# A change to a kernel

A Trainium2 kernel in raw Bass. Each change is traced through the code before it is run; then its result is given, and at the end why.

## The inputs

From the reference program:

~~~python
D_MODEL = 1024
BATCH = 1
SEQ = 2048
DEPTH = 1
DEC_BATCH = 8
DEC_SEQ = 8
PAST_LEN = 16384
PAGE_SIZE = 128
MIX_WIDTH = D_MODEL
POOL_WIDTH = MIX_WIDTH // 2
SSM_WIDTH = MIX_WIDTH - POOL_WIDTH
POOL_WINDOWS = (2, 4, 8, 16)
N_POOL_GROUPS = len(POOL_WINDOWS)
POOL_GROUP = POOL_WIDTH // N_POOL_GROUPS
POOL_BUF = max(POOL_WINDOWS) - 1
SSM_GROUP = 16
N_SSM_GROUPS = SSM_WIDTH // SSM_GROUP
SSM_STATE = 64
DT_MIN = 1e-3
DT_MAX = 1e-1
N_EXPERT_GROUPS = 4
EXPERTS_PER_GROUP = 4
N_EXPERTS = N_EXPERT_GROUPS * EXPERTS_PER_GROUP
EXPERT_TOP_K = 2
EXPERT_HIDDEN = 256
N_MOD = 6
EPS = 1e-6
kernel_name = 'hybrid_pool_s5_hmoe_adaln_step'
~~~

The reference program's inputs, by name, type and shape:

~~~text
x_prompt: float32 [1, 2048, 1024]
x_sample: float32 [8, 8, 1024]
c_prompt: float32 [1, 1024]
c_sample: float32 [8, 1024]
state_pool: float32 [1, 8, 15, 512]
state_ssm_re: float32 [1, 8, 32, 64]
state_ssm_im: float32 [1, 8, 32, 64]
w_ada: float32 [1, 1024, 6144]
b_ada: float32 [1, 6144]
norm1_g: float32 [1, 1024]
w_in: float32 [1, 1024, 1024]
pool_w: float32 [1, 4, 128, 128]
pool_scale: float32 [1, 512]
ssm_a_re: float32 [1, 32, 64]
ssm_a_im: float32 [1, 32, 64]
ssm_log_dt: float32 [1, 32]
ssm_b_re: float32 [1, 32, 64, 16]
ssm_b_im: float32 [1, 32, 64, 16]
ssm_c_re: float32 [1, 32, 16, 64]
ssm_c_im: float32 [1, 32, 16, 64]
ssm_d: float32 [1, 32, 16]
glu_w: float32 [1, 512, 512]
glu_b: float32 [1, 512]
w_out: float32 [1, 1024, 1024]
norm2_g: float32 [1, 1024]
router_w1: float32 [1, 1024, 4]
router_b1: float32 [1, 4]
router_w2: float32 [1, 4, 1024, 4]
router_b2: float32 [1, 4, 4]
exp_w_gate: float32 [1, 16, 1024, 256]
exp_w_up: float32 [1, 16, 1024, 256]
exp_w_down: float32 [1, 16, 256, 1024]
final_norm_g: float32 [1024]
~~~

## The kernel

This version passes the check below. Parts that the changes do not touch are left out, as marked.

~~~python
from contextlib import ExitStack
import numpy as np
import concourse.bass as bass
from concourse import mybir
F32 = mybir.dt.float32
F32R = mybir.dt.float32r
I32 = mybir.dt.int32
BF16 = mybir.dt.bfloat16
ALU = mybir.AluOpType
ACT = mybir.ActivationFunctionType
AX_X = mybir.AxisListType.X
P = 128
D = 1024
KD = D // P
HALF = D // 2
QH = HALF // P
TP = 2048
NSEQ = 8
# ... lines 19 to 22 left out
BLK = 512
NBLK = TP // BLK
TPB = BLK // P
STEP = 8
# ... lines 27 to 29 left out
G = 32
GH = 16
NS = 64
PAIRS = G // 2
# ... lines 34 to 41 left out
CR = 32
MAXT = (2 * TOK + NE * (P - 1)) // P // 2 * 2
class Chain:
    def __init__(self, eng, sem):
        self.eng, self.sem, self.base, self.n = eng, sem, 0, 0
    def link(self, ins):
        self.n += 1
        ins.then_inc(self.sem, 1)
        self.eng.wait_ge(self.sem, self.base + self.n)
class Core:
# ... lines 52 to 56 left out
    def sb(self, stack, name, shape, dt=F32):
        size = 2 if dt == BF16 else 4
        for n in shape[1:]:
            size *= n
        at, full = self.top, f"{self.stage}_{name}"
        self.top = at + (size + 31) // 32 * 32
        assert self.top <= SBUF_BYTES, (full, self.top)
        stack.callback(self.release, at)
        self.where[name] = at
        return self.nc.alloc_sbuf_tensor_at(full, shape, dt, offset=at)
    def over(self, name, shape, base, dt=F32, skip=0):
        return self.nc.alloc_sbuf_tensor_at(f"{self.stage}_{name}", shape, dt, offset=self.where[base] + skip)
# ... lines 69 to 104 left out
CP = 2
NCK = PAIRS // CP
CHUNKS_PER_BLOCK = NCK // NBLK
ADA2_W = D
ADA2_N = 4 * D // ADA2_W
CW = ADA2_W // 4
def front(k, a, T, u_pool, u_ssm, mod_d, mix_d, vb_d, cl_d, kk_d):
# ... lines 112 to 114 left out
    with ExitStack() as st:
        cT = k.sb(st, "cT", [P, KD, CR])
        w_hi = k.sb(st, "w_hi", [P, KD, D], F32R)
        w_lo = k.sb(st, "w_lo", [P, KD, D], F32R)
# ... lines 119 to 121 left out
        raw1 = [k.over(f"raw1_{i}", [P, 2 * D], ("hT_hi", "hT_hi", "hT_lo", "hT_lo")[i], skip=i % 2 * (HP // 2))
                for i in range(4)]
        wraw = [k.over(f"wraw_{h}", [P, KD, BLK], ("hT_hi", "hT_lo")[h], skip=HP) for h in range(2)]
        xraw = k.sb(st, "xraw", [P, TPB, D])
        hf = k.sb(st, "hf", [P, 2, BLK])
        c_sb = k.over("c_sb", [ROWS, D], "hf")
        ust = k.sb(st, "ust", [P, 2, BLK])
# ... lines 129 to 135 stand in the diff
        CL = k.sb(st, "CLst", [P, 2, CP, (STEP + 1) * GH])
        zu = k.sb(st, "zu", [P, 2, BUF + BLK])
        zw = k.sb(st, "zw", [P, 2, BUF + BLK])
        b1 = k.over("b1", [P, BLK], "zw")
        pooled = k.sb(st, "pooled", [P, BLK])
        arow = k.over("arow", [PAIRS, 3, P], "pooled")
        dtrow = k.over("dtrow", [PAIRS, 4], "pooled", skip=3 * P * 4)
# ... lines 143 to 145 left out
        b2 = k.sb(st, "b2", [P, 2, CW])
        modA = k.sb(st, "modA", [P, BLK])
# ... lines 148 to 155 stand in the diff
        n1col = k.sb(st, "n1col", [P, KD])
        pscale = k.sb(st, "pscale", [P, QH])
# ... lines 158 to 164 left out
        psX = k.ps(st, "psX", [P, 2, BLK])
        psC = k.ps(st, "psC", [P, BLK])
        names = ("c_in", "tab_in", "c3_in", "b3_in", "d3_in", "pw_in", "small_in", "b2_in0", "b2_in1",
# ... lines 168 to 174 stand in the diff
        raw2_in = [k.sem(f"fr_raw2_in{i}") for i in range(2)]
        w_in = [k.sem(f"fr_w_in{i}") for i in range(2)]
        ust_out = [k.sem(f"fr_ust_out{i}") for i in range(2)]
        tst_out = [k.sem(f"fr_tst_out{i}") for i in range(2)]
        x_s = a["x_sample"].rearrange("b t d -> (b t) d")
        NA = KD
# ... lines 181 to 187 stand in the diff
            return FILL0 + 2 * c + 1
        def t_steps(m):
            return (2 * (m - 3), 2 * (m - 3) + 1) if 3 <= m <= 6 else ()
        with nc.Block() as block:
            @block.sync
            def _(sp):
# ... lines 194 to 196 left out
                sp.dma_start(c_sb[1:ROWS, :], a["c_sample"]).then_inc(s["c_in"], 16)
# ... lines 198 to 203 stand in the diff
                    sp.dma_start(raw1[t % 4][:], ada[t, :, 0:2 * D]).then_inc(raw1_in[t % 4], 16)
                for t in range(4):
                    ada_first(t)
                for c in range(4):
                    sp.dma_start(b1[CR * c:CR * c + CR, :], a["b_ada"][:, c * BLK:(c + 1) * BLK].broadcast_to([CR, BLK])
                                 ).then_inc(s["small_in"], 16)
                sp.dma_start(n1col[:], a["norm1_g"][0].rearrange("(k p) -> p k", p=P),
                             allow_slow_non_contiguous=True).then_inc(s["small_in"], 16)
                sp.dma_start(xraw[:], a["x_prompt"][0, 0:BLK, :].rearrange("(j p) d -> p j d", p=P)
# ... lines 213 to 230 stand in the diff
                    if n >= 2:
                        sp.wait_ge(s["ada2_mm"], n - 1)
                    sp.dma_start(raw2[:, n % 2, :], ada[t, :, c0:c0 + ADA2_W]).then_inc(raw2_in[n % 2], 16)
                def bias_second(j):
                    if j >= 2:
                        sp.wait_ge(s["a2_ev"], j - 1)
                    for c in range(4):
                        c0 = 2 * D + j * ADA2_W + c * CW
                        sp.dma_start(b2[CR * c:CR * c + CR, j % 2, :], a["b_ada"][:, c0:c0 + CW].broadcast_to([CR, CW])
                                     ).then_inc(s[f"b2_in{j % 2}"], 16)
                def mod_store(j):
                    sp.wait_ge(s["a2_ev"], j + 1)
                    for c in range(4):
                        c0 = 2 * D + j * ADA2_W + c * CW
                        sp.dma_start(mod_d[:, c0:c0 + CW], modrow[CR * c:CR * c + ROWS, j % 2, :]).then_inc(s[f"mod_out{j % 2}"], 16)
                def vb_store(c):
                    f = vb_fill(c)
                    sp.wait_ge(s["x_evac"], f + 1)
                    sp.dma_start(vb_d[:, :, c * CP:(c + 1) * CP, :],
                                 tst[:, f % 2, :].rearrange("p (i k n) -> p i k n", i=2, k=CP)).then_inc(tst_out[f % 2], 16)
# ... lines 251 to 258 stand in the diff
                def pool_store(b, q):
                    sp.wait_ge(s["p_evac"], 4 * b + q + 1)
                    sp.dma_start(mix_d[q * P:(q + 1) * P, b * BLK:(b + 1) * BLK], pst[:]).then_inc(s["p_out"], 16)
                def x_load(b):
# ... lines 263 to 266 left out
                    else:
# ... lines 268 to 274 stand in the diff
                for b in range(NBLK):
                    for m in range(KD):
                        sp.wait_ge(s["u_evac"], 8 * b + m + 1)
                        if m >= QH:
                            c0 = NSEQ + b * (BLK // STEP)
                            sp.dma_start(u_ssm[(m - QH) * P:(m - QH + 1) * P, :, c0:c0 + BLK // STEP],
# ... lines 281 to 302 left out
                sp.wait_ge(s["tail_ok"], 1 + QH * NBLK)
                sp.dma_start(u_pool[:, 0:BUF].rearrange("(q p) j -> p q j", p=P), tail[:]).then_inc(s["tail_out"], 16)
                mod_store(ADA2_N - 1)
                kk_store(NCK - 1)
# ... lines 307 to 315 left out
                sp.wait_ge(s["cl_out"], 16 * NCK)
# ... lines 317 to 323 stand in the diff
            def _(pool):
# ... lines 325 to 330 stand in the diff
                pool.iota(cnt_i[:], [[1, 16]], base=1, channel_multiplier=0).then_inc(s["cnt_i_ok"], 1)
                pool.memset(tail[:], 0.0).then_inc(s["tail_ok"], 1)
                pool.wait_ge(s["tail_ok"], 1)
                for b in range(NBLK):
                    for q, w in enumerate(WINDOWS):
# ... lines 336 to 339 left out
                        pool.tensor_copy(tail[:, q, :], u[:, BLK:BLK + BUF]).then_inc(s["tail_ok"], 1)
# ... lines 341 to 348 left out
                        if b == 0:
                            if q == 0:
                                pool.wait_ge(s["cnt_ok"], 1)
                            h = BUF + 16
                            pool.tensor_tensor(zc[:, BUF:h], zc[:, BUF:h], cnt[:, q, :], ALU.mult).then_inc(s["pool_step"], 1)
# ... lines 354 to 357 left out
                        pool.wait_ge(s["tail_ok"], n + 2)
# ... lines 359 to 361 left out
            def _(pe):
                idt = k.ident
# ... lines 364 to 380 left out
                def turn(b, t, rows, tiles):
# ... lines 382 to 385 left out
                    for j in range(tiles):
                        mm = pe.transpose(psT[:, t % 2, j * P:j * P + rows], xraw[0:rows, j, t * P:(t + 1) * P],
                                          idt[0:rows, 0:rows])
                    mm.then_inc(s["t_done"], 1)
                def product(b, m):
# ... lines 391 to 396 left out
                    for t in range(KD):
                        mm = matmul3(pe, psM[:, m % 2, :], w_hi[:, t, m * P:(m + 1) * P], w_lo[:, t, m * P:(m + 1) * P],
                                     hT_hi[:, b % 2, t, :], hT_lo[:, b % 2, t, :], t == 0, t == KD - 1)
                    mm.then_inc(s["mm_done"], 1)
                def fill(f):
                    if f >= 2:
                        pe.wait_ge(s["x_evac"], f - 1)
                    return psX[:, f % 2, :]
                def vb_turn(c):
                    x = fill(vb_fill(c))
                    pe.wait_ge(s["wb_ready"], c + 1)
                    for i in range(2):
                        for j in range(CP):
                            mm = pe.transpose(x[:, (i * CP + j) * P:(i * CP + j + 1) * P], WB[:, i, j, :], idt[:])
                    mm.then_inc(s["x_fill"], 1)
# ... lines 412 to 426 stand in the diff
                        pe.wait_ge(s["pw_in"], 32)
# ... lines 428 to 434 left out
                for t in range(KD):
                    mm = pe.transpose(psC[:, t * ROWS:(t + 1) * ROWS], cs[:, t * P:(t + 1) * P], idt[0:ROWS, 0:ROWS])
# ... lines 437 to 440 left out
                pe.wait_ge(s["dt_row"], 1)
# ... lines 442 to 447 stand in the diff
                    turn(0, t, P, TPB)
                pe.wait_ge(s["mod_sb"], 1)
                for q in range(4):
                    mm = pe.transpose(psC[:, q * P:(q + 1) * P], modA[:, q * P:(q + 1) * P], idt[:])
# ... lines 452 to 463 stand in the diff
                        ada_second(8 * b + m)
                        if m in VB_AT:
                            vb_turn(2 * b + VB_AT[m])
                        if m in POOL_AT:
                            pooled_product(b, POOL_AT[m])
                        if m in KK_AT:
                            kk_product(2 * b + KK_AT[m])
# ... lines 471 to 477 left out
                for n in range(2):
                    c = slice(n * BLK, (n + 1) * BLK)
                    for t in range(KD):
                        mm = matmul3(pe, psM[0:TS, n, :], hT_hi[:, NBLK % 2, t, 0:TS], hT_lo[:, NBLK % 2, t, 0:TS],
                                     w_hi[:, t, c], w_lo[:, t, c], t == 0, t == KD - 1)
# ... lines 483 to 489 left out
            def _(act):
                def norm(b, rows, tiles):
                    act.wait_ge(s["x_in"], 16 * b + 16)
                    for j in range(tiles):
                        if 4 * b + j:
                            act.wait_ge(s["sq"], 4 * b + j)
                        act.activation(junk[0:rows, :], xraw[0:rows, j, :], ACT.Square, accum_out=ss[0:rows, j:j + 1]
                                       ).then_inc(s["sq"], 1)
                    act.wait_ge(s["ms"], b + 1)
                    act.activation(ss[0:rows, 2 * TPB:2 * TPB + tiles], ss[0:rows, TPB:TPB + tiles],
# ... lines 500 to 506 left out
                def evac(b, m):
                    act.wait_ge(s["mm_done"], 8 * b + m + 1)
                    if m < QH:
                        if 4 * b + m >= 2:
                            act.wait_ge(s["pooled_ok"], 4 * b + m - 1)
                        act.copy(zu[:, m % 2, BUF:], psM[:, m % 2, :]).then_inc(s["u_evac"], 1)
                    else:
                        if 2 * b + (m - QH) // 2:
# ... lines 515 to 525 stand in the diff
                    if n:
                        act.wait_ge(s["p_out"], 16 * n)
                    else:
                        act.wait_ge(s["pw_in"], 32)
                    act.activation(pst[:], psC[:], ACT.Copy, scale=pscale[:, q:q + 1]).then_inc(s["p_evac"], 1)
                act.wait_ge(s["c_in"], 32)
# ... lines 532 to 537 stand in the diff
                norm(0, P, TPB)
                act.wait_ge(s["modt_sb"], 4)
                for t in range(KD):
                    modulate(0, t)
                for h in range(2):
                    act.wait_ge(w_in[h], 16)
# ... lines 544 to 552 stand in the diff
                        if m == 1:
                            if b + 1 < NBLK:
                                norm(b + 1, P, TPB)
# ... lines 556 to 570 stand in the diff
                act.wait_ge(ust_out[0], 16 * 2 * NBLK)
                act.copy(ust[:, 0, 0:QH * TS], psT[:, 0, 0:QH * TS]).then_inc(s["u_evac"], 1)
                act.wait_ge(ust_out[1], 16 * 2 * NBLK)
                act.copy(ust[:, 1, 0:QH * TS].rearrange("p (m s c) -> p m s c", m=QH, s=STEP),
# ... lines 575 to 577 left out
            def _(dve):
# ... lines 579 to 630 left out
                def more_powers():
                    m = 1
                    while m < STEP:
                        bc = [PW[:, i, m:m + 1, :].broadcast_to([P, m, PAIRS]) for i in range(2)]
# ... lines 635 to 647 left out
                    tt(S[14], S[14], S[15], ALU.add)
                    ch.link(tt(S[16], S[16], S[17], ALU.subtract))
# ... lines 650 to 662 stand in the diff
                        dve.wait_ge(s["x_fill"], vb_fill(c - 1) + 1)
                    n = CP * STEP * GH
                    t = [t4[:, j, 0:n].rearrange("p (k t h) -> p k t h", k=CP, h=GH) for j in range(4)]
                    pb = [PW[:, i, 0:STEP, ks].rearrange("p t k -> p k t").unsqueeze(3).broadcast_to([P, CP, STEP, GH])
                          for i in range(2)]
                    bb = [Bb[:, i, ks].unsqueeze(2).broadcast_to([P, CP, STEP, GH]) for i in range(2)]
                    wo = [WB[:, i].rearrange("p k (t h) -> p k t h", h=GH) for i in range(2)]
                    cmul(wo[0], wo[1], pb[0], pb[1], bb[0], bb[1], t)
                    dve.sem_inc(s["wb_ready"], 1)
                def cl_chunk(c):
                    ks = slice(c * CP, (c + 1) * CP)
                    if c:
# ... lines 675 to 681 stand in the diff
                    cb = [C[:, i, ks].unsqueeze(2).broadcast_to([P, CP, STEP + 1, GH]) for i in range(2)]
                    co = [CL[:, i].rearrange("p k (t h) -> p k t h", h=GH) for i in range(2)]
                    cmul(co[0], co[1], pb[0], pb[1], cb[0], cb[1], t, neg_i=True)
                    dve.sem_inc(s["cl_ready"], 1)
# ... lines 686 to 693 stand in the diff
                        dst = (ph[:, j, 0, :], ph[:, j, 1, :])
                        cmul(dst[0], dst[1], src[0], src[1], src[0], src[1], S[16:20])
                        unit(dst[0], dst[1], S[16], S[17])
                def normalise(b, rows, tiles):
                    dve.wait_ge(s["sq"], 4 * b + tiles)
                    ts(ss[0:rows, TPB:TPB + tiles], ss[0:rows, 0:tiles], 1.0 / D, EPS, ALU.mult, ALU.add
                       ).then_inc(s["ms"], 1)
                    dve.wait_ge(s["rt"], b + 1)
                    dve.reciprocal(ss[0:rows, 3 * TPB:3 * TPB + tiles],
                                   ss[0:rows, 2 * TPB:2 * TPB + tiles]).then_inc(s["rstd"], 1)
                    dve.wait_ge(s["rstd"], b + 1)
                    for j in range(tiles):
                        ins = ts(xraw[0:rows, j, :], xraw[0:rows, j, :], ss[0:rows, 3 * TPB + j:3 * TPB + j + 1], None,
                                 ALU.mult)
                    ins.then_inc(s["xn_done"], 1)
                def split(b, t, w):
                    dve.wait_ge(s["hf_done"], 8 * b + t + 1)
                    hi, lo = hT_hi[:, b % 2, t, 0:w], hT_lo[:, b % 2, t, 0:w]
                    dve.tensor_copy(hi, hf[:, t % 2, 0:w]).then_inc(s["hi_done"], 1)
# ... lines 713 to 718 stand in the diff
                        tt(w_lo[:, 2 * j:2 * j + 2, c], wraw[h][:, 2 * j:2 * j + 2, :],
                           w_hi[:, 2 * j:2 * j + 2, c].bitcast(F32), ALU.subtract).then_inc(s["w_l"], 1)
                def mod_row(j):
                    dve.wait_ge(s["ada2_mm"], KD * (j + 1))
                    dve.wait_ge(s[f"b2_in{j % 2}"], 64 * (j // 2 + 1))
                    if j >= 2:
                        dve.wait_ge(s[f"mod_out{j % 2}"], 64 * (j // 2))
# ... lines 726 to 732 stand in the diff
                exp(dtrow[:, 2:4], dtrow[:, 0:2], [sm[0:PAIRS, j, 0:2] for j in (20, 21, 22)],
                    sm[0:PAIRS, 23, 0:2].bitcast(I32))
                dve.tensor_copy(arow[:, 2, :].rearrange("k (g p) -> k g p", g=2),
                                dtrow[:, 2:4].unsqueeze(2).broadcast_to([PAIRS, 2, NS])).then_inc(s["dt_row"], 1)
                dve.wait_ge(s["cnt_i_ok"], 1)
                ch.link(dve.tensor_copy(cnt[:, QH, :], cnt_i[:]))
                for q, w in enumerate(WINDOWS):
                    ins = ts(cnt[:, q, :], cnt[:, QH, :], float(w), None, ALU.min)
                ch.link(ins)
                dve.reciprocal(cnt[:, 0:QH, :], cnt[:, 0:QH, :]).then_inc(s["cnt_ok"], 1)
                dve.wait_ge(s["x_evac"], 1)
# ... lines 744 to 749 left out
                mc = psC[:].rearrange("p (q c r) -> p c q r", c=4, r=CR)
                for c in range(2):
                    dve.tensor_copy(B1[:, 4 * c:4 * c + 4, :], mc[:, c, :, 0:ROWS]).then_inc(s["modt_sb"], 1)
                for c in range(2):
                    stt(out=A1[:, 4 * c:4 * c + 4, :], in0=mc[:, 2 + c, :, 0:ROWS], scalar=1.0,
                        in1=n1col[:, 4 * c:4 * c + 4].unsqueeze(2).broadcast_to([P, 4, ROWS]),
                        op0=ALU.add, op1=ALU.mult).then_inc(s["modt_sb"], 1)
# ... lines 757 to 763 stand in the diff
                for b in range(NBLK):
# ... lines 765 to 776 left out
                    for t in range(KD):
                        if b + 1 == NBLK:
# ... lines 779 to 781 left out
                            tt(h, ps, A1[:, t, 1:ROWS].unsqueeze(2).broadcast_to([P, NSEQ, LSEQ]), ALU.mult
                               ).then_inc(s["hs"], 1)
                            dve.wait_ge(s["hs"], t + 1)
                            tt(h, h, B1[:, t, 1:ROWS].unsqueeze(2).broadcast_to([P, NSEQ, LSEQ]), ALU.add
# ... lines 786 to 796 left out
def mixers(k, a, o, T_, u_pool, u_ssm, mix_d, g_d, vb_d, cl_d, kk_d):
# ... lines 798 to 800 left out
    with ExitStack() as st:
        U = k.sb(st, "U", [P, G, NCH])
        H = k.sb(st, "H", [P, 2, PAIRS, NCH + 1])
# ... lines 804 to 806 left out
        CL = k.sb(st, "CL", [P, 2, PAIRS, (STEP + 1) * GH])
# ... lines 808 to 825 left out
        psX = k.ps(st, "psX", [P, 4, BLK])
# ... lines 827 to 833 left out
        order = ["hist", "h0", "np_s", "np_p"] + [f"V{i}" for i in range(2 * PAIRS)] + \
            [f"Y{i}" for i in range(G)] + ["fin_p", "fin_s"]
        at = {n: i for i, n in enumerate(order)}
        with nc.Block() as block:
            @block.sync
            def _(sp):
                for i in range(STEP):
                    sp.dma_start(U[i * GH:(i + 1) * GH, :, :],
                                 u_ssm[:, STEP - 1 - i, :].rearrange("(g h) c -> h g c", h=GH)).then_inc(s["u_in"], 16)
# ... lines 843 to 854 left out
                sp.dma_start(pscale[:], a["pool_scale"][0].rearrange("(q p) -> p q", p=P),
                             allow_slow_non_contiguous=True).then_inc(s["pw_in"], 16)
                for i in range(2):
                    sp.dma_start(CL[:, i], cl_d[:, i]).then_inc(s["cl_in"], 16)
                sp.wait_ge(s["t_zero"], 1)
                for i in range(STEP):
                    t = STEP - 1 - i
                    sp.dma_start(T[i * GH:(i + 1) * GH, :, t * GH:P], kk_d[:, :, 0:P - t * GH]).then_inc(s["t_in"], 16)
# ... lines 863 to 865 left out
            def _(pool):
# ... lines 867 to 869 left out
                pool.wait_ge(s["x_evac"], at["hist"] + 1)
# ... lines 871 to 883 left out
            def _(pe):
                idt = k.ident
                def slot(n):
                    i = at[n]
                    if i >= 4:
                        pe.wait_ge(s["x_evac"], i - 3)
# ... lines 890 to 903 left out
                mm.then_inc(s["x_fill"], 1)
# ... lines 905 to 908 left out
                mm.then_inc(s["x_fill"], 1)
# ... lines 910 to 913 left out
                mm.then_inc(s["x_fill"], 1)
# ... lines 915 to 917 left out
                mm.then_inc(s["x_fill"], 1)
                pe.wait_ge(s["u_in"], 16 * STEP)
                pe.wait_ge(s["vb_in"], 32)
                for p in range(PAIRS):
                    for i in range(2):
# ... lines 923 to 926 left out
                        mm.then_inc(s["x_fill"], 1)
# ... lines 928 to 932 left out
                for g in range(G):
                    p, g2 = divmod(g, 2)
# ... lines 935 to 940 left out
                    mm.then_inc(s["x_fill"], 1)
# ... lines 942 to 944 left out
                mm.then_inc(s["x_fill"], 1)
# ... lines 946 to 949 left out
                mm.then_inc(s["x_fill"], 1)
            @block.scalar
            def _(act):
                def evac(n, out, rows=P, w=BLK, func=None, f=None):
                    i = at[n]
                    act.wait_ge(s["x_fill"], i + 1)
# ... lines 956 to 958 left out
                    (act.activation(out, x, func) if func else act.copy(out, x)).then_inc(s["x_evac"], 1)
# ... lines 960 to 964 left out
                act.wait_ge(s["x_evac"], at["np_p"] + 1)
                act.dma_start(o["pool_s"][0, :, BUF - LSEQ:BUF, :], nprow[:, 0, :]).then_inc(s["np_out"], 16)
                act.dma_start(o["pool_p"][0, 0], nprow[0:BUF, 1, :]).then_inc(s["np_out"], 16)
                for p in range(PAIRS):
                    for i in range(2):
                        n = at[f"V{2 * p + i}"]
                        act.wait_ge(s["x_fill"], n + 1)
                        act.copy(vs[:, i, p, :], psX[:, n % 4, 0:NSEQ])
                        act.copy(H[:, i, p, NSEQ + 1:NCH + 1], psX[:, n % 4, NSEQ:NCH]).then_inc(s["x_evac"], 1)
# ... lines 974 to 982 left out
                for g in range(G):
# ... lines 984 to 986 left out
                    act.wait_ge(s["x_evac"], at[f"Y{g}"] + 1)
# ... lines 988 to 991 left out
                act.wait_ge(s["x_evac"], at["fin_s"] + 1)
# ... lines 993 to 998 left out
                for u in range(2):
                    act.wait_ge(y_out[u], 16 * (G // 2))
                    act.wait_ge(p_out[u], 32)
            @block.vector
            def _(dve):
# ... lines 1004 to 1022 left out
                dve.wait_ge(s["x_evac"], at["h0"] + 1)
                for i in range(2):
                    dve.tensor_copy(H[:, i, :, 0:NSEQ].rearrange("p k b -> p b k"), h0[:, i])
                    ins = dve.memset(H[:, i, :, NSEQ:NSEQ + 1], 0.0)
                ins.then_inc(s["h_head"], 1)
                n0, PER = ch.n, 8
                with dve.Fori(0, PAIRS - 1, 2) as p0:
                    ch.base, ch.n = p0 * (PER // 2) + n0, 0
                    dve.wait_ge(s["x_evac"], p0 * 2 + (at["V3"] + 1))
# ... lines 1032 to 1059 left out
                for i in range(2):
                    ins = tt(fin_s[:, i], fin_t[:, i], vs[:, i].rearrange("p k b -> p b k"), ALU.add)
                ins.then_inc(s["fin_ok"], 1)
def glu(k, a, g_d, mix_d, wo_hi, wo_lo):
    nc = k.nc
    k.stage = "glu"
    CB = BLK // STEP
    with ExitStack() as st:
# ... lines 1068 to 1085 left out
        with nc.Block() as block:
            def g_load(sp, b, u, w):
                c0 = b * CB + NSEQ if w == BLK else 0
                for q in range(QH):
                    sp.dma_start(gf[:, u, q, 0:w].rearrange("p (s c) -> p s c", s=STEP),
                                 g_d[q * P:(q + 1) * P, :, bass.ds(c0, w // STEP)]).then_inc(g_in[u], 16)
            @block.sync
            def _(sp):
# ... lines 1094 to 1096 left out
                sp.dma_start(gb[:], a["glu_b"][0].rearrange("(q p) -> p q", p=P),
                             allow_slow_non_contiguous=True).then_inc(gb_in, 16)
# ... lines 1099 to 1118 left out
            def _(act):
                act.wait_ge(gw_in, 16)
                act.copy(gw_hi[:], gw[:]).then_inc(gw_h, 1)
                def split_hi(b):
# ... lines 1123 to 1126 left out
                    act.copy(g_hi[:, u, :, 0:w], gf[:, b % 3, :, 0:w]).then_inc(ghi, 1)
                split_hi(0)
                act.wait_ge(gb_in, 16)
                for b in range(NBLK + 1):
                    u, w = b % 2, BLK if b < NBLK else TS
                    for m in range(QH):
                        if m == 1 and b < NBLK:
                            split_hi(b + 1)
                        if m == 3 and b < WP:
                            act.wait_ge(wraw_in[b % 2], 16 * (b // 2 + 1))
                            act.copy(wo_hi[:, :, b * BLK // 2:(b + 1) * BLK // 2], wraw[:, b % 2]).then_inc(wo_h, 1)
# ... lines 1138 to 1189 left out
def out_projection(k, a, mod_d, mix_d, acc_d, x2s_d, h2_d, wo_hi, wo_lo, lg):
# ... lines 1191 to 1193 left out
    with ExitStack() as st:
# ... lines 1195 to 1221 left out
        LAST = NT - 1
        mixv = mix_d.rearrange("(k p) n -> p k n", p=P)
        x_s = a["x_sample"].rearrange("b t d -> (b t) d")
        with nc.Block() as block:
            @block.sync
            def _(sp):
                def load_mix(t, u):
                    c0 = t * P if isinstance(t, int) else sp.snap(t * P)
                    sp.dma_start(mixf[:, u], mixv[:, :, bass.ds(c0, P)]).then_inc(m_in[u], 16)
                def load_x(t, u):
                    c0 = t * P if isinstance(t, int) else sp.snap(t * P)
                    sp.dma_start(xt[:, u, :], a["x_prompt"][0, bass.ds(c0, P), :]).then_inc(xt_in[u], 16)
                def store(t, u, rows):
                    c0 = t * P if isinstance(t, int) else sp.snap(t * P)
                    sp.wait_ge(h2_done, t + 1)
                    x2 = x2s_d[:, :] if rows == TS else acc_d[bass.ds(c0, rows), :]
                    sp.dma_start(x2, xt[0:rows, u, :]).then_inc(xt_out[u], 16)
                    sp.dma_start(h2_d[bass.ds(c0, rows), :], h2[0:rows, u, :]).then_inc(h2_out[u], 16)
                for u in range(2):
                    load_mix(u, u)
                for i, (dst, c0) in enumerate(((g1, 2 * D), (sh2, 3 * D), (a2, 4 * D))):
                    sp.dma_start(dst[:, 0, :], mod_d[0:1, c0:c0 + D].broadcast_to([P, D])).then_inc(rows_in, 16)
                    sp.dma_start(dst[0:TS, 1, :], mod_d[1:ROWS, c0:c0 + D].unsqueeze(1)
                                 .broadcast_to([NSEQ, LSEQ, D])).then_inc(rows_in, 16)
                sp.dma_start(n2[:], a["norm2_g"].broadcast_to([P, D])).then_inc(rows_in, 16)
# ... lines 1247 to 1250 left out
                sp.dma_start(rb[:, 0:4], a["router_b1"].broadcast_to([P, 4])).then_inc(rw_in, 16)
# ... lines 1252 to 1280 left out
            def _(act):
                def split_hi(t, u):
# ... lines 1283 to 1285 left out
                    act.copy(m_hi[:, u], mixf[:, u]).then_inc(mhi, 1)
                def norm(t, u, rows):
                    act.wait_ge(x2_done, t + 1)
                    act.activation(junk[0:rows, :], xt[0:rows, u, :], ACT.Square,
                                   accum_out=ss[0:rows, u, 0:1]).then_inc(sq, 1)
                    act.wait_ge(ms, t + 1)
                    act.activation(ss[0:rows, u, 2:3], ss[0:rows, u, 1:2], ACT.Sqrt).then_inc(rt, 1)
# ... lines 1293 to 1421 left out
        self.w_lo = k.sb(st, "we_lo", [P, 2, KD, 2 * FH], F32R)
# ... lines 1423 to 1449 left out
def routing(k, a, h2_d, lg, R, W):
    nc = k.nc
    k.stage = "routing"
    with ExitStack() as st:
        sb = lambda n, s, d=F32: k.sb(st, n, s, d)
# ... lines 1455 to 1501 left out
        with nc.Block() as block:
# ... lines 1503 to 1518 left out
            def _(act):
# ... lines 1520 to 1524 left out
                for h in range(4):
                    act.copy(W.w_hi[:, 0, 2 * h:2 * h + 2, :], W.wraw[:, 0, 2 * h:2 * h + 2, :]).then_inc(W.whi, 1)
                act.wait_ge(W.draw_in[0], 16)
                act.copy(W.d_hi[:, 0], W.draw[:, 0]).then_inc(W.dhi, 1)
# ... lines 1529 to 1657 left out
def experts(k, a, h2_d, acc_d, mod_d, R, W):
    nc = k.nc
    k.stage = "experts"
    with ExitStack() as st:
        wraw, draw, w_hi, w_lo, d_hi, d_lo = W.wraw, W.draw, W.w_hi, W.w_lo, W.d_hi, W.d_lo
# ... lines 1663 to 1671 left out
        g2 = k.sb(st, "g2", [P, D])
# ... lines 1673 to 1675 left out
        psX = k.ps(st, "psX", [P, D])
# ... lines 1677 to 1691 left out
        with nc.Block() as block:
            @block.sync
            def _(sp):
                sp.dma_start(g2[:], mod_d[0:1, 5 * D:6 * D].broadcast_to([P, D])).then_inc(g2_in, 16)
# ... lines 1696 to 1731 left out
            def _(act):
                last = last_tile(act)
                def split_gu(e, parts):
                    u = slice(e % 2, e % 2 + 1) if isinstance(e, int) else bass.ds(act.snap(e & 1), 1)
                    act.wait_ge(raw_ok, e + 1)
                    for h in parts:
                        q = slice(h * 2, h * 2 + 2)
                        act.copy(w_hi[:, u, q, :], wraw[:, u, q, :]).then_inc(whi, 1)
                def split_d(e):
                    u = slice(e % 2, e % 2 + 1) if isinstance(e, int) else bass.ds(act.snap(e & 1), 1)
                    act.wait_ge(draw_ok, e + 1)
                    act.copy(d_hi[:, u], draw[:, u]).then_inc(dhi, 1)
                def x_hi_of(t, u):
                    act.wait_ge(xt_ps, t + 1)
                    act.copy(x_hi[:, u], psX[:].rearrange("p (k n) -> p k n", k=KD)).then_inc(xhi, 1)
# ... lines 1747 to 1751 left out
                def hidden_hi(t):
# ... lines 1753 to 1755 left out
                    act.copy(t_hi[:], psH[:].rearrange("p (k n) -> p k n", k=FQ)).then_inc(hthi, 1)
# ... lines 1757 to 1902 left out
def final_norm(k, a, o, acc_d, x2s_d, mod_d):
    nc = k.nc
    k.stage = "final_norm"
    LAST = NT - 1
    with ExitStack() as st:
# ... lines 1908 to 1910 left out
        g2 = k.sb(st, "g2", [TS, D])
# ... lines 1912 to 1918 left out
        with nc.Block() as block:
            @block.sync
            def _(sp):
# ... lines 1922 to 1925 left out
                for t in range(LAST):
                    sp.dma_start(x3[:, t, :], acc_d[t * P:(t + 1) * P, :]).then_inc(x_in[t], 16)
                    if t == 0:
                        sp.dma_start(gn[:], a["final_norm_g"].unsqueeze(0).broadcast_to([P, D])).then_inc(rows_in, 16)
# ... lines 1930 to 1938 left out
            def _(act):
                for i, t in enumerate(ORDER):
                    rows = P if t < LAST else TS
# ... lines 1942 to 1948 left out
                    act.activation(ss[0:rows, t, 2:3], ss[0:rows, t, 1:2], ACT.Sqrt).then_inc(rt, 1)
            @block.vector
            def _(dve):
# ... lines 1952 to 1954 left out
                dve.tensor_tensor(xs, xs, g2[:], ALU.mult).then_inc(gated, 1)
# ... lines 1956 to 1970 left out
        self.to = k.sb(st, "to", [P, NCOL], I32)
# ... lines 1972 to 1975 left out
def hybrid_step(nc, a, o):
    with ExitStack() as s0:
        k = Core(nc, s0)
        k.ident = k.sb(s0, "ident", [P, P])
# ... lines 1980 to 1989 left out
        kk_d = k.dram("kk_d", [GH, G, P])
# ... lines 1991 to 2003 left out
        with ExitStack() as st:
            k.stage = "weights"
            W = ExpertWeights(k, st)
# ... lines 2007 to 2023 left out
~~~

## The check

Each version is built for the chip and then run in the instruction-level simulator with its race detector on. The run must end, and the outputs must be finite and agree with the reference within bounds. A version can fail by a data race, a semaphore race, a deadlock, NaN or inf, wrong values, a read of memory that it has not written, or a refusal by the build. The simulator fills memory that was never written with NaN and refuses most reads of bytes that still belong to an earlier tile. The race detector takes semaphore waits and drains, with what follows from them, as order. Queue order serves between TensorE's matmuls and transposes, except in the row-tile case below; on another engine it does not order a compute instruction's write after an earlier compute instruction's read, whatever the distance. It also counts as data races, when nothing orders them, two engines on one PSUM bank and 32-partition quadrant, reads included; two matmuls from different row tiles of one tiling mode into one bank and quadrant; and two Pool instructions in which different Q7 cores both read or both write the same 16 partitions, the cores being counted from each operand's start partition. A wait on an engine's compute instruction covers its earlier compute instructions. Most reads of SBUF or PSUM bytes last written under another tensor's name are refused, padding included.

## Change 1, to the kernel above

~~~diff
--- before.py
+++ after.py
@@ -129,7 +129,8 @@
         cs = k.over("cs", [ROWS, D], "ust")
         raw2 = k.sb(st, "raw2", [P, 2, ADA2_W])
         u_s = k.over("u_s", [TS, 2, HALF], "raw2")
-        crow = k.over("crow", [GH, 2, G * NS], "raw2")
+        crow = k.over("crow", [GH, 2, G * NS], "w_lo")
+        brow = k.over("brow", [PAIRS, 2, 2 * GH * NS], "w_lo", skip=16 * P * GH)
         t4 = k.sb(st, "t4", [P, 4, CP * (STEP + 1) * GH])
         WB = k.sb(st, "WB", [P, 2, CP, P])
         tst = k.sb(st, "tst", [P, 2, BLK])
@@ -148,8 +149,9 @@
         B = k.sb(st, "B", [P, 2, PAIRS, GH])
         Bb = k.sb(st, "Bb", [P, 2, PAIRS, GH])
         C = k.sb(st, "C", [P, 2, PAIRS, GH])
-        dd = k.sb(st, "dd", [GH, G, GH])
-        dskip = k.sb(st, "dskip", [GH, G])
+        dd = k.sb(st, "dd", [P, NCK, GH])
+        diag = k.sb(st, "diag", [P, 2, GH])
+        dskip = k.sb(st, "dskip", [P, NCK])
         ss = k.sb(st, "ss", [P, 4 * TPB])
         A1 = k.sb(st, "A1", [P, KD, ROWS])
         B1 = k.sb(st, "B1", [P, KD, ROWS])
@@ -168,7 +170,7 @@
                  "ident_ok", "ct_zero", "silu_done", "ct_ps", "ct_sb", "dt_row", "arg", "sins", "ada_mm", "mod_sb",
                  "modt_ps", "modt_sb", "w_h", "w_l", "x_in", "sq", "ms", "rt", "rstd", "xn_done", "t_done", "hf_done",
                  "hi_done", "lo_done", "hs", "mm_done", "u_evac", "us_done", "ada2_mm", "a2_ev", "mod_out0", "mod_out1", "wb_ready",
-                 "cl_ready", "cl_out", "x_fill", "x_evac", "kk_half", "kk_add", "cnt_i_ok", "cnt_ok", "tail_ok", "pool_step",
+                 "cl_ready", "cl_out", "x_fill", "x_evac", "kk_add", "cnt_i_ok", "cnt_ok", "tail_ok", "pool_step",
                  "pooled_ok", "p_mm", "p_evac", "p_out", "tail_out", "dve_step")
         s = {n: k.sem("fr_" + n) for n in names}
         raw1_in = [k.sem(f"fr_raw1_in{i}") for i in range(4)]
@@ -181,7 +183,7 @@
         VB_AT = {1: 0, 5: 1}
         KK_AT = {4: 0, 7: 1}
         POOL_AT = {2: 0, 3: 1, 4: 2, 6: 3}
-        FILL0 = 2
+        FILL0 = 3
         def vb_fill(c):
             return FILL0 + 2 * c
         def kk_fill(c):
@@ -198,6 +200,11 @@
                 for i, n in enumerate(("ssm_a_re", "ssm_a_im")):
                     sp.dma_start(arow[:, i, :], a[n][0].rearrange("(k g) p -> k (g p)", g=2)).then_inc(s["tab_in"], 16)
                 sp.dma_start(dtrow[:, 0:2], a["ssm_log_dt"][0].rearrange("(k g) -> k g", g=2)).then_inc(s["tab_in"], 16)
+                for i, n in enumerate(("ssm_c_re", "ssm_c_im")):
+                    sp.dma_start(crow[:, i, :].rearrange("h (g p) -> h g p", g=G),
+                                 a[n][0].rearrange("g h p -> h g p")).then_inc(s["c3_in"], 16)
+                for i, n in enumerate(("ssm_b_re", "ssm_b_im")):
+                    sp.dma_start(brow[:, i, :], a[n][0].rearrange("(k g) p h -> k (g p h)", g=2)).then_inc(s["b3_in"], 16)
                 def ada_first(t):
                     if t >= 4:
                         sp.wait_ge(s["ada_mm"], t - 3)
@@ -213,18 +220,15 @@
                              ).then_inc(s["x_in"], 16)
                 for t in range(4, NA):
                     ada_first(t)
-                for i, n in enumerate(("ssm_c_re", "ssm_c_im")):
-                    sp.dma_start(crow[:, i, :].rearrange("h (g p) -> h g p", g=G),
-                                 a[n][0].rearrange("g h p -> h g p")).then_inc(s["c3_in"], 16)
                 for h in range(2):
                     sp.dma_start(wraw[h][:], w[:, :, h * BLK:(h + 1) * BLK]).then_inc(w_in[h], 16)
-                for i, n in enumerate(("ssm_b_re", "ssm_b_im")):
-                    sp.dma_start(B[:, i], a[n][0].rearrange("(k g) p h -> (g p) k h", g=2)).then_inc(s["b3_in"], 16)
                 sp.dma_start(pw[:], a["pool_w"][0].rearrange("q c d -> c q d")).then_inc(s["pw_in"], 16)
                 sp.dma_start(pscale[:], a["pool_scale"][0].rearrange("(q p) -> p q", p=P),
                              allow_slow_non_contiguous=True).then_inc(s["pw_in"], 16)
-                sp.dma_start(dskip[:], a["ssm_d"][0].rearrange("g h -> h g"),
-                             allow_slow_non_contiguous=True).then_inc(s["d3_in"], 16)
+                sp.wait_ge(s["ct_zero"], 2)
+                for i in range(4):
+                    sp.dma_start(dskip[CR * i:CR * i + GH, :], a["ssm_d"][0].rearrange("(n c) h -> c h n", c=4)[i],
+                                 allow_slow_non_contiguous=True).then_inc(s["d3_in"], 16)
                 def ada_second(n):
                     j, t = divmod(n, KD)
                     c0 = 2 * D + j * ADA2_W
@@ -251,8 +255,8 @@
                 def kk_store(c):
                     f = kk_fill(c)
                     sp.wait_ge(s["kk_add"], c + 1)
-                    sp.dma_start(kk_d[:, 2 * CP * c:2 * CP * (c + 1), :],
-                                 tst[0:GH, f % 2, :].rearrange("h (g n) -> h g n", n=P)).then_inc(tst_out[f % 2], 16)
+                    for i in range(4):
+                        sp.dma_start(kk_d[:, 4 * c + i, :], tst[CR * i:CR * i + GH, f % 2, 0:P]).then_inc(tst_out[f % 2], 16)
                 def cl_store(c):
                     sp.wait_ge(s["cl_ready"], c + 1)
                     sp.dma_start(cl_d[:, :, c * CP:(c + 1) * CP, :], CL[:]).then_inc(s["cl_out"], 16)
@@ -268,7 +272,6 @@
                         sp.dma_start(xraw[0:TS, 0, :], x_s).then_inc(s["x_in"], 16)
                 for j in range(2):
                     bias_second(j)
-                sp.wait_ge(s["x_fill"], 2)
                 for n in range(2):
                     ada_second(n)
                 x_load(1)
@@ -317,7 +320,7 @@
                 for u in range(2):
                     sp.wait_ge(s[f"mod_out{u}"], 64 * (ADA2_N // 2))
                 for u in range(2):
-                    sp.wait_ge(tst_out[u], 16 * NCK)
+                    sp.wait_ge(tst_out[u], (64, 16)[u] * NCK)
                 sp.wait_ge(ust_out[0], 16 * (2 * NBLK + 1))
                 sp.wait_ge(ust_out[1], 16 * (2 * NBLK + QH))
             @block.gpsimd
@@ -325,6 +328,7 @@
                 ch = Chain(pool, s["pool_step"])
                 pool.memset(k.ident[:], 0.0).then_inc(s["ident_ok"], 1)
                 pool.memset(cT[:], 0.0).then_inc(s["ct_zero"], 1)
+                pool.memset(dskip[:], 0.0).then_inc(s["ct_zero"], 1)
                 pool.wait_ge(s["ident_ok"], 1)
                 pool.affine_select(out=k.ident[:], in_=k.ident[:], compare_op=ALU.not_equal, fill=1.0, base=0,
                                    pattern=[[-1, P]], channel_multiplier=1).then_inc(s["ident_ok"], 1)
@@ -412,15 +416,13 @@
                 def kk_product(c):
                     x = fill(kk_fill(c))
                     pe.wait_ge(s["cl_ready"], c + 1)
-                    for g2 in range(2):
-                        r = slice(NS * g2, NS * g2 + NS)
-                        if g2:
-                            pe.wait_ge(s["kk_half"], c + 1)
+                    for i in range(2):
                         for j in range(CP):
-                            for i in range(2):
-                                mm = pe.matmul(x[0:GH, (2 * j + g2) * P:(2 * j + g2 + 1) * P], Bb[r, i, c * CP + j, :],
-                                               CL[r, i, j, 0:P], start=i == 0, stop=i == 1)
-                        mm.then_inc(s["x_fill"] if g2 else s["kk_half"], 1)
+                            for g2 in range(2):
+                                r, o0 = slice(NS * g2, NS * g2 + NS), CR * (2 * j + g2)
+                                mm = pe.matmul(x[o0:o0 + GH, 0:P], Bb[r, i, c * CP + j, :], CL[r, i, j, 0:P],
+                                               start=i == 0, stop=i == 1)
+                    mm.then_inc(s["x_fill"], 1)
                 def pooled_product(b, q):
                     n = 4 * b + q
                     if n == 0:
@@ -442,6 +444,21 @@
                 for i in range(3):
                     mm = pe.transpose(psX[:, 0, i * PAIRS:(i + 1) * PAIRS], arow[:, i, :], idt[0:PAIRS, 0:PAIRS])
                 mm.then_inc(s["x_fill"], 1)
+                pe.wait_ge(s["c3_in"], 32)
+                x = fill(1)
+                for i in range(2):
+                    for p in range(PAIRS):
+                        c0 = (i * PAIRS + p) * GH
+                        mm = pe.transpose(x[:, c0:c0 + GH], crow[:, i, p * P:(p + 1) * P], idt[0:GH, 0:GH])
+                mm.then_inc(s["x_fill"], 1)
+                pe.wait_ge(s["b3_in"], 32)
+                x = fill(2)
+                for i in range(2):
+                    for h in range(GH):
+                        c0 = (i * GH + h) * PAIRS
+                        mm = pe.transpose(x[:, c0:c0 + PAIRS], brow[:, i, :].rearrange("k (q h) -> k h q", h=GH)[:, h],
+                                          idt[0:PAIRS, 0:PAIRS])
+                mm.then_inc(s["x_fill"], 1)
                 for t in range(2, NA):
                     ada_first(t)
                 for t in range(2):
@@ -452,12 +469,6 @@
                 mm.then_inc(s["modt_ps"], 1)
                 for t in range(2, KD):
                     turn(0, t, P, TPB)
-                pe.wait_ge(s["c3_in"], 32)
-                for i in range(2):
-                    for p in range(PAIRS):
-                        c0 = (i * PAIRS + p) * GH
-                        mm = pe.transpose(psX[:, 1, c0:c0 + GH], crow[:, i, p * P:(p + 1) * P], idt[0:GH, 0:GH])
-                mm.then_inc(s["x_fill"], 1)
                 for b in range(NBLK):
                     for m in range(KD):
                         product(b, m)
@@ -515,11 +526,11 @@
                             act.wait_ge(ust_out[m % 2], 16 * (2 * b + (m - QH) // 2))
                         act.copy(ust[:, m % 2, :].rearrange("p (s c) -> p c s", s=STEP),
                                  psM[:, m % 2, :].rearrange("p (c s) -> p c s", s=STEP)).then_inc(s["u_evac"], 1)
-                def table(f, rows):
+                def table(f, w, parts):
                     act.wait_ge(s["x_fill"], f + 1)
                     if f >= FILL0 + 2:
-                        act.wait_ge(tst_out[f % 2], 16 * ((f - FILL0) // 2))
-                    act.copy(tst[0:rows, f % 2, :], psX[0:rows, f % 2, :]).then_inc(s["x_evac"], 1)
+                        act.wait_ge(tst_out[f % 2], 16 * parts * ((f - FILL0) // 2))
+                    act.copy(tst[:, f % 2, 0:w], psX[:, f % 2, 0:w]).then_inc(s["x_evac"], 1)
                 def pooled_out(b, q):
                     n = 4 * b + q
                     act.wait_ge(s["p_mm"], n + 1)
@@ -532,6 +543,13 @@
                 act.activation(cs[:], c_sb[:], ACT.Silu).then_inc(s["silu_done"], 1)
                 act.wait_ge(s["x_fill"], 1)
                 act.copy(sm[:, 0:3, :].rearrange("p a k -> p (a k)"), psX[:, 0, 0:3 * PAIRS]).then_inc(s["x_evac"], 1)
+                act.wait_ge(s["x_fill"], 2)
+                act.copy(C[:].rearrange("p a k h -> p (a k h)"), psX[:, 1, :]).then_inc(s["x_evac"], 1)
+                act.wait_ge(s["x_fill"], 3)
+                for i in range(2):
+                    ins = act.copy(B[:, i].rearrange("p k h -> p h k"),
+                                   psX[:, 0, i * GH * PAIRS:(i + 1) * GH * PAIRS].rearrange("p (h k) -> p h k", h=GH))
+                ins.then_inc(s["x_evac"], 1)
                 act.wait_ge(s["arg"], 1)
                 act.activation(sm[:, 9, :], sm[:, 7, :], ACT.Sin)
                 act.activation(sm[:, 10, :], sm[:, 8, :], ACT.Sin).then_inc(s["sins"], 1)
@@ -544,9 +562,6 @@
                     for j in range(4):
                         act.copy(w_hi[:, 2 * j:2 * j + 2, h * BLK:(h + 1) * BLK], wraw[h][:, 2 * j:2 * j + 2, :]
                                  ).then_inc(s["w_h"], 1)
-                    if h == 0:
-                        act.wait_ge(s["x_fill"], 2)
-                        act.copy(C[:].rearrange("p a k h -> p (a k h)"), psX[:, 1, :]).then_inc(s["x_evac"], 1)
                 for b in range(NBLK):
                     for m in range(KD):
                         evac(b, m)
@@ -556,15 +571,15 @@
                             else:
                                 norm(NBLK, TS, 1)
                         if m - 1 in VB_AT:
-                            table(vb_fill(2 * b + VB_AT[m - 1]), P)
+                            table(vb_fill(2 * b + VB_AT[m - 1]), BLK, 1)
                         if m - 1 in POOL_AT:
                             pooled_out(b, POOL_AT[m - 1])
                         if m - 1 in KK_AT:
-                            table(kk_fill(2 * b + KK_AT[m - 1]), GH)
+                            table(kk_fill(2 * b + KK_AT[m - 1]), P, 4)
                         if b + 1 < NBLK:
                             for t in t_steps(m):
                                 modulate(b + 1, t)
-                    table(kk_fill(2 * b + 1), GH)
+                    table(kk_fill(2 * b + 1), P, 4)
                 act.wait_ge(s["mm_done"], 8 * NBLK + 1)
                 act.copy(u_s[:, 0, :], psM[0:TS, 0, :]).then_inc(s["us_done"], 1)
                 act.wait_ge(s["mm_done"], 8 * NBLK + 2)
@@ -650,13 +665,16 @@
                     tt(S[14], S[14], S[13], ALU.mult)
                     ch.link(tt(S[15], S[16], S[13], ALU.mult))
                 def input_rows():
-                    dve.wait_ge(s["b3_in"], 32)
+                    dve.wait_ge(s["x_evac"], 3)
                     kb = [S[14 + i].unsqueeze(2).broadcast_to([P, PAIRS, GH]) for i in range(2)]
                     t = [t4[:, j, 0:PAIRS * GH].rearrange("p (k h) -> p k h", k=PAIRS) for j in range(4)]
                     cmul(Bb[:, 0], Bb[:, 1], B[:, 0], B[:, 1], kb[0], kb[1], t)
-                    dve.wait_ge(s["d3_in"], 16)
-                    ch.link(tt(dd[:], dskip[:].unsqueeze(2).broadcast_to([GH, G, GH]),
-                               k.ident[0:GH, 0:GH].unsqueeze(1).broadcast_to([GH, G, GH]), ALU.mult))
+                    tt(diag[:, 0, :], k.ident[:, 0:GH], k.ident[:, CR:CR + GH], ALU.add)
+                    ch.link(tt(diag[:, 1, :], k.ident[:, 2 * CR:2 * CR + GH], k.ident[:, 3 * CR:3 * CR + GH], ALU.add))
+                    ch.link(tt(diag[:, 0, :], diag[:, 0, :], diag[:, 1, :], ALU.add))
+                    dve.wait_ge(s["d3_in"], 64)
+                    ch.link(tt(dd[:], dskip[:].unsqueeze(2).broadcast_to([P, NCK, GH]),
+                               diag[:, 0, :].unsqueeze(1).broadcast_to([P, NCK, GH]), ALU.mult))
                 def vb_chunk(c):
                     ks = slice(c * CP, (c + 1) * CP)
                     if c:
@@ -675,7 +693,7 @@
                         dve.wait_ge(s["x_fill"], kk_fill(c - 1) + 1)
                         dve.wait_ge(s["cl_out"], 16 * c)
                     else:
-                        dve.wait_ge(s["x_evac"], 2)
+                        dve.wait_ge(s["x_evac"], 3)
                     t = [t4[:, j, :].rearrange("p (k t h) -> p k t h", k=CP, h=GH) for j in range(4)]
                     pb = [PW[:, i, :, ks].rearrange("p t k -> p k t").unsqueeze(3).broadcast_to([P, CP, STEP + 1, GH])
                           for i in range(2)]
@@ -686,8 +704,8 @@
                 def kk_diag(c):
                     f = kk_fill(c)
                     dve.wait_ge(s["x_evac"], f + 1)
-                    x = tst[0:GH, f % 2, :].rearrange("h (g n) -> h g n", n=P)[:, :, 0:GH]
-                    tt(x, x, dd[:, 2 * CP * c:2 * CP * (c + 1), :], ALU.add).then_inc(s["kk_add"], 1)
+                    x = tst[:, f % 2, 0:GH]
+                    tt(x, x, dd[:, c, :], ALU.add).then_inc(s["kk_add"], 1)
                 def phases(j0, j1):
                     for j in range(j0, j1):
                         src = (ph[:, j - 1, 0, :], ph[:, j - 1, 1, :]) if j else (S[10], S[9])
@@ -713,6 +731,8 @@
                     dve.wait_ge(s["hi_done"], 8 * b + t + 1)
                     tt(lo, hf[:, t % 2, 0:w], hi.bitcast(F32), ALU.subtract).then_inc(s["lo_done"], 1)
                 def weights_lo(h):
+                    if h == 0:
+                        dve.wait_ge(s["x_fill"], 3)
                     for j in range(4):
                         dve.wait_ge(s["w_h"], 4 * h + j + 1)
                         c = slice(h * BLK, (h + 1) * BLK)
@@ -726,7 +746,7 @@
                     tt(modrow[:, j % 2, :], psA[:, 0:CW], b2[:, j % 2, :], ALU.add
                        ).then_inc(s["a2_ev"], 1)
                 dve.wait_ge(s["ct_ps"], 1)
-                dve.wait_ge(s["ct_zero"], 1)
+                dve.wait_ge(s["ct_zero"], 2)
                 dve.tensor_copy(cT[:, :, 0:ROWS], psC[:, 0:KD * ROWS].rearrange("p (k r) -> p k r", r=ROWS)
                                 ).then_inc(s["ct_sb"], 1)
                 dve.wait_ge(s["tab_in"], 48)
@@ -757,7 +777,6 @@
                 for t in range(KD):
                     split(0, t, BLK)
                 weights_lo(0)
-                dve.wait_ge(s["x_fill"], 2)
                 more_powers()
                 weights_lo(1)
                 input_rows()
~~~

### Trace

1. The diff in order.
- Buffers: `crow` moves from `raw2` to `w_lo`. New `brow` [16, 2, 2048] goes over `w_lo` with `skip=16 * P * GH`.
- `dd`, `diag` and `dskip` become 128-partition tensors.
- Semaphores: `kk_half` goes. `FILL0` goes from 2 to 3.
- Sync: the loads of `crow` and `brow` move ahead of `ada_first`. `dskip` loads in four parts after `ct_zero` 2. `kk_store` makes four stores. A `wait_ge(x_fill, 2)` goes, and the final `tst_out` counts are 64 and 16.
- Pool: memset of `dskip`.
- PE: `kk_product` writes four quadrants of a bank, and the `crow` and `brow` transposes become fills 1 and 2.
- ACT: `table(f, w, parts)`; evacuations of C and B right after fill 0.
- DVE: `input_rows`, `cl_chunk`, `kk_diag`, `weights_lo` and a `ct_zero` wait change; one `x_fill` wait goes.

2. Fill numbering. `vb_fill(c)` = 3, 5, ... 17 uses bank 1 and `kk_fill(c)` = 4, 6, ... 18 uses bank 0. Fill 2 (bank 0) waits for `x_evac` 1 and fill 3 (bank 1) waits for 2. Fill 4 waits for 3. ACT increments once each for `sm`, C and B, in that order. The chain is consistent.

3. `kk_product` banks and row tiles. `o0 = CR * (2 * j + g2)` gives 0, 32 for j=0 and 64, 96 for j=1. Rows 0:64 write quadrants 0 and 2, and rows 64:128 write quadrants 1 and 3. Do two row tiles meet in one quadrant? No, g2 fixes the parity of the quadrant. `start=i == 0` clears only bank × quadrant, by the Trainium skill's PSUM page, so the four open groups do not disturb one another. Removing `kk_half` is covered by this split.

4. `table(kk, P, 4)` reads all 128 partitions of bank 0, columns 0:128, though each quadrant has only 16 fresh rows. Are rows 16..31 ever written? Fill 2 transposes write `x[:, c0:c0 + PAIRS]` for c0 = 0..496, all 128 partitions. Those bytes are finite leftovers of `psX`, and the stores take only 16 rows of each quadrant.

5. Store counts. For kk at f=6, `(6-3)//2` = 1 and the wait is 64; at f=18 it is 64*7. For vb at f=5 the wait is 16. At the end bank 0 has 64*8 and bank 1 has 16*8, matching `(64, 16)[u] * NCK`.

6. Diagonal. Group 4c+i corresponds to 2j+g2 = i. `"(n c) h -> c h n"` with index i gives [16, 8], which fits `dskip[CR*i:CR*i+16, :]`. `diag` sums four identity slices, so row 32i+h has its one at column h. Gap rows of `dskip` come from the memset, ordered before the DMAs by `ct_zero` 2. DVE waits for `d3_in` 64. The links order both halves of `diag`. This is sound.

7. B layout. `brow` holds (g p h) per pair. `"k (q h) -> k h q"` at h has shape [16, 128] and the transpose lands in column (i*16+h)*16+k. ACT reads "(h k)" and writes `B` through "p h k". The indices agree, and the input is 16 partitions with an identity of 16.

8. Protection of `w_lo`. `weights_lo(0)` waits for `x_fill` 3, after both sets of transposes, before its first write to `w_lo`. That holds for `crow`. Does it cover `brow` as well? The byte ranges decide.
- `w_lo` is [P, 8, 1024] at 4 bytes, 32768 bytes per partition.
- `crow` is 2 * 2048 * 4 = 16384 bytes, so it takes w_lo+0 .. 16384.
- `skip` is added to the offset as bytes in `offset=self.where[base] + skip`. Its value is 16 * 128 * 16 = 32768.
- `brow` is 2 * (2 * 16 * 64) * 4 = 16384 bytes, so it takes w_lo+32768 .. w_lo+49152.

`brow` therefore lies entirely past the end of `w_lo`, and `over` has no bound check.

9. What lies there? `sb` allocates upwards from `self.top`, so the next `k.sb` after `w_lo` owns those bytes. Lines 119 to 121 are left out. `hT_hi` and `hT_lo` must be allocated there, since `raw1` uses both as bases on the next printed line and neither precedes `w_lo` in the printed code. The names and order are not printed, but either of the two coming next gives the same picture: `raw1_0` and `raw1_1`, or `raw1_2` and `raw1_3`, at skip 0 and `HP // 2`. Each is [P, 2048] fp32, 8192 bytes. `wraw` is [P, 8, 512] fp32, 16384 bytes, at skip HP; with HP the 16 KiB half, the two `raw1` tensors cover exactly the 16384 bytes of `brow`, on partitions 0..15 too.

10. Order between the writers. Sync issues the `brow` loads (`b3_in`), then at once `ada_first(0)` .. `ada_first(3)`. For t < 4 there is no wait at all: `if t >= 4: sp.wait_ge(s["ada_mm"], t - 3)`. So the DMA into `raw1` and the DMA into `brow` hit the same bytes with no semaphore between. The Trainium skill's DMA page says two DMAs through one engine are not ordered, only a completion wait orders them. It is a write-write race on every schedule.

11. Reader side. PE transposes `brow` after `b3_in` 32, while the `raw1` loads are unordered with that read, and later `raw1` loads (t = 4..7) wait only on `ada_mm`. B would receive ada weights. The conflict at the DMA writes comes earlier.

12. Remaining places. `crow` leaves `raw2`, so dropping sync's `x_fill` 2 wait loses nothing for `ada_second`. `cl_chunk(0)` waits for `x_evac` 3, which covers C and B. The ACT waits for `x_fill` 2 and 3 need only `c3_in`, `b3_in` and `dt_row`, none of which shows a dependence on later ACT work, so no cycle appears.

13. Weighing. One fault stands: `brow` sits 16 KiB too high, over the staging buffers of the first ada loads. It depends on unprinted lines only for which `hT` buffer follows. The first symptom expected is a data race between the `brow` load and a `raw1` load.

Verdict before the run: it fails with a data race (chance of passing: 4 in 100).

### Result

The version failed with a data race.

~~~text
RaceCondition: Single-core race (core 0)
WRITE(front_raw1_0_58) without proper synchronization with prior op WRITE(front_brow_72) that updates fr_b3_in to 16, but this WRITE only waited on fr_b3_in >= 0. Both are SDMA packets (numbered per (queue, engine) ring, over the whole run, in the order their producers registered them): prior is packets on HWDGE queue of SP (qSPDynamicHW) engines 0,1,2,3,4,5,6,7,8,9,10,11,12,13,14,15 (#7 on engine 0); current is packets on HWDGE queue of SP (qSPDynamicHW) engines 0,1,2,3,4,5,6,7,8,9,10,11,12,13,14,15 (#9 on engine 0): the two DMAs spray these bytes over their engines differently (or the simula [cut]
Prior Instruction I-112 :  SP DMACopy out=[dt.float32@front_brow_72_set:[[4096, 16], [1, 2048]]] in=[dt.float32@in_ssm_b_re_set:[[2048, 16], [1, 2048]]] queue=qSPDynamicHW mode=Copy oob_is_err=True cce_op=AluOpType.bypass single_packet=False ant_dge_precooked=True  update:S[fr_b3_in]+=16
Current Instruction I-114 :  SP DMACopy out=[dt.float32@front_raw1_0_58_set:[[2048, 128], [1, 2048]]] in=[dt.float32@in_w_ada_set:[[6144, 128], [1, 2048]]] queue=qSPDynamicHW mode=Copy oob_is_err=True cce_op=AluOpType.bypass single_packet=False ant_dge_precooked=True  update:S[fr_raw1_in0]+=16
~~~

## Trying a fix

Step 8 found this fault and step 10 its order: `brow`, placed at `skip=16 * P * GH`, starts past `w_lo`. I-112 writes `front_brow_72` and I-114 writes `front_raw1_0_58` with `fr_b3_in` >= 0 only. Halving the skip to 16384 bytes seats `brow` after `crow`, inside `w_lo`.

~~~diff
--- before.py
+++ after.py
@@ -131,5 +131,5 @@
         u_s = k.over("u_s", [TS, 2, HALF], "raw2")
         crow = k.over("crow", [GH, 2, G * NS], "w_lo")
-        brow = k.over("brow", [PAIRS, 2, 2 * GH * NS], "w_lo", skip=16 * P * GH)
+        brow = k.over("brow", [PAIRS, 2, 2 * GH * NS], "w_lo", skip=8 * P * GH)
         t4 = k.sb(st, "t4", [P, 4, CP * (STEP + 1) * GH])
         WB = k.sb(st, "WB", [P, 2, CP, P])
~~~

`crow` takes bytes 0 to 16384 of `w_lo` and `brow` 16384 to 32768, exactly its end, so neither meets `raw1` or `wraw`. The wait for `x_fill` 3 in `weights_lo(0)` now guards both. No space or count changes. The remaining risk is a fault hidden so far, such as in the four-quadrant `kk_product` or in an unprinted line; the printed waits and store counts agree, so a pass is likely. Chance of passing: 90 in 100.

The patched version passed the check.

The pass confirms that moving `brow` alone removes the race, and it shows the quadrant products, new fills and store counts passing together, none tested apart; the patched version was not run on a chip. The patch cures the fault: it changes one byte offset, adds no order and gives up no part of the change. The printed code shows no other place to mend.

## Why change 1 failed

`over` adds `skip` in bytes and its printed body has no bound check, so whether an overlay fits its base rests on its own arithmetic. Beyond that, the Trainium skill's DMA page decides: a completion wait orders the writes of two DMAs, a shared queue does not. Before the change `B` was loaded straight into its own tensor, so no overlay of it could meet `raw1`. A chip would be harmed: either load may land last, and PE may transpose ada weights as B, or the ada product may read B's rows.

The trace in hindsight. The forecast of the trace was right, and by the true cause. Step 8 decided it, with the two 32768-byte sums; step 10 named the missing wait and the pair of writes. Step 9 rested on left-out lines for the neighbour and for `HP`. The result settles that `raw1_0`, hence `hT_hi`, overlaps the first half of `brow`; it does not show that the two `raw1` tensors "cover exactly the 16384 bytes".

Step 12 is false in "need only `c3_in`, `b3_in` and `dt_row`": fill 2, which raises `x_fill` to 3, also waits for `x_evac` 1. ACT gives that one earlier, so no cycle follows, and the pass agrees. Step 11 is too wide in "the `raw1` loads are unordered with that read": the loop after the new transposes is `range(2, NA)`, so PE takes t = 0 and 1 before them, and if its left-out `ada_first` waits for `raw1_in`, as its matmuls need, those two loads come before the read. The loads of t = 4 and 5, which wait only for `ada_mm` 1 and 2, remain unordered with it. The patched version keeps the fills, the quadrant products and the store counts of steps 2 to 7, so they hold under the check.

To carry over. When a tensor is overlaid on another with a byte `skip`, add skip and size and compare the sum with the base tensor's bytes; if it runs over, look for waits that order its load and its reads against every conflicting access to whatever lies behind.
